# A change to a kernel

A Trainium2 kernel in raw Bass. Each change is traced through the code before it is run; then its result is given, and at the end why.

## The inputs

From the reference program:

~~~python
D_MODEL = 1024
BATCH = 1
SEQ = 512
DEPTH = 2
N_MEM = 256
EPS = 1e-6
HEAD_DIM = 128
RET_HEADS = D_MODEL // (2 * HEAD_DIM)
RET_DK = HEAD_DIM
RET_DV = HEAD_DIM
RET_CHUNK = 128
ROPE_BASE = 10000.0
HG_HEADS = D_MODEL // (2 * HEAD_DIM)
HG_DK = HEAD_DIM
HG_DV = HEAD_DIM
HG_CHUNK = 64
F_FLOOR = 1e-6
DSA_HEADS = D_MODEL // HEAD_DIM
DSA_HD = HEAD_DIM
DSA_BRANCHES = ((128, 1), (512, 4), (2048, 16))
DSA_BLOCK = 128
REL_BUCKETS = 32
REL_MAX_DIST = 2048
XA_HEADS = 4
XA_HD = D_MODEL // XA_HEADS
D_FF = ((8 * D_MODEL // 3 + 127) // 128) * 128
CONV_W = 3
N_EVEN = (DEPTH + 1) // 2
N_ODD = DEPTH // 2
EV_SIZES = (RET_HEADS * RET_DK, RET_HEADS * RET_DK, RET_HEADS * RET_DV, RET_HEADS * RET_DV,
            HG_HEADS * HG_DK, HG_HEADS * HG_DK, HG_HEADS * HG_DV, HG_HEADS * HG_DV)
EV_IN = sum(EV_SIZES)
EV_OUT = RET_HEADS * RET_DV + HG_HEADS * HG_DV
OD_IN = 3 * DSA_HEADS * DSA_HD
OD_OUT = DSA_HEADS * DSA_HD
CTX_LEN = 256
GRID_W = 64
A_GROUPS = 4
def setup_inputs(seed=0):
    out = dict(first_inputs(seed))
    for name, value in second_inputs(seed + 1).items():
        if name != "x":
            out[name + "_2"] = value
    return out
def setup_inputs(seed=0):
    import zlib
    import numpy as np
    out = dict(_drawn_inputs(seed))
    spreads = {}
    factors = {'ev_ret_norm_g': 4.965,
     'ev_hg_norm_g': 4.69,
     'od_q_norm_g': 8.0,
     'od_k_norm_g': 8.0,
     'xa_norm_g': 8.0,
     'xa_mem_norm_g': 8.0,
     'xa_q_norm_g': 8.0,
     'xa_k_norm_g': 8.0,
     'ffn_conv_b': 6.347,
     'norm_mix_w_2': 3.115,
     'norm_ffn_w_2': 3.083,
     'ab_sgu_norm_w_2': 8.0,
     'ab_sgu_b_2': 8.0,
     'ab_rel_bias_2': 8.0,
     'cd_decay_w_fwd_2': 4.219,
     'cd_decay_b_fwd_2': 22.373,
     'cd_decay_w_bwd_2': 3.999,
     'cd_decay_b_bwd_2': 22.876,
     'cd_head_norm_w_2': 8.0}
    for name, (base, spread) in spreads.items():
        noise = np.random.default_rng([zlib.crc32(name.encode()), seed]).standard_normal(out[name].shape)
        drawn = base * np.exp(spread * noise) if base else spread * noise
        out[name] = jnp.asarray(drawn.astype(out[name].dtype))
    for name, factor in factors.items():
        out[name] = (out[name] * factor).astype(out[name].dtype)
    return out
~~~

## The kernel

This version passes the check below. Parts that the changes do not touch are left out, as marked.

~~~python
from contextlib import ExitStack
import numpy as np
import concourse.bass as bass
from concourse import mybir
F32 = mybir.dt.float32
F32R = mybir.dt.float32r
I32 = mybir.dt.int32
ALU = mybir.AluOpType
ACT = mybir.ActivationFunctionType
AX = mybir.AxisListType
P = 128
D = 1024
KD = D // P
SEQ = 512
SIDE = 256
TX = SEQ // P
TS = SIDE // P
TALL = TX + TS
ALL = SEQ + SIDE
# ... lines 20 to 30 left out
GRID_W = 64
N_BUCKETS = 32
WIN = 14
# ... lines 34 to 54 left out
        same = (s >> (lv + 1)) == (t >> (lv + 1))
# ... lines 56 to 104 left out
    plan, at = {}, 0
# ... lines 106 to 109 left out
class Kernel:
    def __init__(self, nc, ctx, ins, out):
        self.nc, self.ins, self.out = nc, ins, out
# ... lines 113 to 116 left out
        self.MT = nc.alloc_sbuf_tensor_at("MT", [P, KD, SIDE], F32, offset=base + TX * D * 4)
# ... lines 118 to 148 left out
        self.ps = ctx.enter_context(nc.psum_tensor("ps", [P, 8, BANK], F32))
# ... lines 150 to 153 left out
        self.signals, self.latest, self.entry, self.lane = {}, {"main": {}, "lane": {}}, {}, None
# ... lines 155 to 173 left out
    def operands(self):
# ... lines 175 to 177 left out
        def pair(kk, a, b):
            if a < SEQ:
                return [self.slots[:, home[kk], i, a:b] for i in range(2)]
            at = kk % 2 * SIDE - SEQ
# ... lines 182 to 206 left out
        at = 2 * KD * SEQ + (s - RING) * KD * P
# ... lines 208 to 286 left out
        self.k, self.engine, self.key, self.lane, self.total, self.base, self.held, self._handle = k, engine, key, lane, 0, 0, 0, None
# ... lines 288 to 294 left out
    def up(self, by):
        self.total += by
        if self.engine != "dma":
            self.k.latest[self.lane][self.engine] = (self.handle, self.total)
        return self.handle, by
def stage_sems(k, stage, *names, counts=None):
    lane = "main" if counts is None else "lane"
    lanes = ["main"] if k.lane else ["main", "lane"]
# ... lines 303 to 309 left out
        engine, what = name.split(":")
# ... lines 311 to 328 left out
    def up(self, by):
        return self.shared.up(by)
# ... lines 331 to 333 left out
        self.at = {e: 0.0 for e in self.bodies}
# ... lines 335 to 379 left out
    I, first = k.ins, {}
    def begin(name):
        first[name] = len(k.chunks)
    tiles = lambda w: w.rearrange("(k p) n -> p k n", p=P)
# ... lines 384 to 418 left out
        gate, up = I["ffn_w_in"][l][:, 0:D_FF], I["ffn_w_in"][l][:, D_FF:2 * D_FF]
# ... lines 420 to 451 left out
    before = lambda g, who: sum(owner(x) == who for x in range(g))
    s_mm_done, s_dve_freed, s_act_freed, s_dve_chain, s_act_chain = stage_sems(k, name, "pe:mm_done", "dve:dve_freed", "act:act_freed", "dve:dve_chain", "act:act_chain")
    block = k.block
    bank = lambda g: k.ps[:, banks[g % nb], :]
# ... lines 456 to 486 left out
def norm_transpose(k, name, tiles, scale, shift, end):
# ... lines 488 to 495 left out
    width = lambda g: SEQ if g < KD else SIDE
    place_of = lambda g: slice(0, SEQ) if g < KD else slice(SEQ, ALL)
    bank = lambda g: k.ps[:, g % nx, :] if g < KD else k.ps[:, 4 + (g - KD) // 2, (g % 2) * SIDE:(g % 2 + 1) * SIDE]
# ... lines 499 to 626 left out
    operands = k.operands()
# ... lines 628 to 632 left out
    of = [[g for g, x in enumerate(groups) if x[0] == i] for i in range(n)]
    owner = (lambda g: "act") if act_fn else (lambda g: "dve" if rows or g % 2 == 0 else "act")
    before = lambda g, who: sum(owner(x) == who for x in range(g))
# ... lines 636 to 737 left out
def project_rows(k, name, first, ncols, kt, tiles, evac, evac_on="both", y=None, loads=(), square=False, flow=True,
# ... lines 739 to 744 left out
    owner = {"both": lambda g: "dve" if g % 2 == 0 else "act", "act": lambda g: "act",
             "dve": lambda g: "dve"}[evac_on]
    before = lambda g, who: sum(owner(x) == who for x in range(g))
# ... lines 748 to 762 left out
    bank = lambda g: k.ps[:, banks[g % nb], :]
    slot = lambda q, j: KQ * (q % 2) + j
    operands = k.operands()
# ... lines 766 to 849 left out
def project_token(k, name, first, ncols, dst, tiles, act_fn=None, loads=(), scaled=None, **where):
# ... lines 851 to 855 left out
    return project_rows(k, name, first, ncols, KD, tiles, evac, "act" if act_fn else "both", loads=loads, **where)
# ... lines 857 to 862 left out
    sums = k.ps[:, 0:4, :]
# ... lines 864 to 994 left out
    bank = lambda c, t: k.ps[:, bank_of(c, t), :]
# ... lines 996 to 1148 left out
        self.bank, self.value, self.xn = bank, value, xn
# ... lines 1150 to 1156 left out
        at = lambda base: self.k.modT[self.l][:, base + kk, i:i + 1]
# ... lines 1158 to 1194 left out
class SideNorm:
    def __init__(self, k, name, l, which, added, rows, banks):
# ... lines 1197 to 1200 left out
        self.turn = Turn(k, name, "side", l, which,
                         lambda g: k.ps[:, banks[g // 2 % 2], g % 2 * SIDE:(g % 2 + 1) * SIDE],
                         lambda g: rows[:, 4 + g % 4, 0:SIDE],
# ... lines 1204 to 1254 left out
    two = lambda x: x.rearrange("p (a b) -> p a b", a=2)
    turn = Turn(k, name, "x", l, which, lambda g: k.ps[:, main_banks[TX + g % 4], :], lambda g: rows[:, 8 + g % 4, 0:SEQ],
                lambda t, g: rows[:, 2 * t + g // 4, g % 4 * P:(g % 4 + 1) * P])
    halves, sums, rstd = k.stat[:, 16:24], k.stat[:, 0:TX], k.stat[:, 8:8 + TX]
# ... lines 1259 to 1418 left out
        self.k, self.after, self.banks, self.seen = k, after, banks, []
# ... lines 1420 to 1431 left out
        ins = pe.matmul(k.ps[:, self.banks[0], :], k.ones[:], k.sum_of_squares, start=True, stop=True)
# ... lines 1433 to 1457 left out
class Memory:
    def __init__(self, k, name, side, gain, squares, total, scale, after, banks):
        self.k, self.side, self.gain, self.squares, self.total, self.scale = k, side, gain, squares, total, scale
        self.after, self.banks, self.seen = after, banks, []
# ... lines 1462 to 1470 left out
    def tile(self, kk, i):
        at = kk % 2 * SIDE
        return self.k.slots[:, self.side + kk // 2, i, at:at + SIDE]
    def square(self, kk):
        return self.squares[:, kk % 2] if kk else self.total
    def tensor(self, pe, g):
# ... lines 1477 to 1482 left out
        pe.matmul(k.ps[:, self.banks[0], 0:SIDE], k.ones[:], self.total, start=True, stop=True)
# ... lines 1484 to 1489 left out
    def scalar(self, act, i):
# ... lines 1491 to 1498 left out
        if i == 4:
            act.wait_ge(*self.s_sums(1))
            act.activation(self.scale, k.ps[:, self.banks[0], 0:SIDE], ACT.Sqrt, scale=1.0 / D,
# ... lines 1502 to 1558 left out
    columns = Columns(k, name, home, gain)
# ... lines 1560 to 1639 left out
    per = len(heads[0])
    bank = lambda h: k.ps[:, base + h % 4, 0:w]
# ... lines 1642 to 1739 left out
def attention(k, name, units, nk, scores, table, v_of, width, out_of, bufs, end=0):
    L, Pb, PT = bufs
    sm = lambda what, u: k.stat[:, 16 + 8 * what + u % 8:17 + 8 * what + u % 8]
    nb = lambda it: -(-nk(it) // P)
    n = len(units)
    ev = {}
    tot = 0
    for u, (h, it) in enumerate(units):
        tot += -(-nb(it) // 4)
        ev[u] = tot
    s_scores, s_logits, s_negmax, s_exp, s_recip, s_transposed, s_pt, s_pv, s_out = stage_sems(k, name, "pe:scores", "dve:logits", "dve:negmax", "act:exp", "dve:recip", "pe:transposed", "act:pt", "pe:pv", "dve:out")
# ... lines 1751 to 1756 left out
    def _(pe):
        k.join(pe, "pe", "dve", "act", "pool")
        def do_scores(u):
            h, it = units[u]
            if u >= 2:
                pe.wait_ge(*s_logits(u - 1))
            scores(pe, h, it, [sbank(u, 0), sbank(u, 1)]).then_inc(*s_scores.up(1))
        def do_transposes(u):
            h, it = units[u]
# ... lines 1766 to 1772 left out
        def do_pv(u):
            h, it = units[u]
# ... lines 1775 to 1789 left out
    def _(dve):
        def softmax_front(u):
            h, it = units[u]
            dve.wait_ge(*s_scores(u + 1))
# ... lines 1794 to 1796 left out
            for a in range(0, w, BANK):
                b = min(w, a + BANK)
                src = sbank(u, a // BANK)[:, 0:b - a]
                tb = table(h, it, a, b) if table else None
                dst = L[:, u % 2, a:b]
# ... lines 1802 to 1808 left out
            ins.then_inc(*s_logits.up(1))
            dve.wait_ge(*s_logits(u + 1))
            dve.tensor_reduce(sm(0, u), L[:, u % 2, 0:w], AX.X, ALU.max,
                              negate=True).then_inc(*s_negmax.up(1))
        def take_out(u):
            h, it = units[u]
# ... lines 1815 to 1825 left out
    def _(act):
        def copy_pt(u):
            h, it = units[u]
# ... lines 1829 to 1835 left out
        for u in range(n + 2):
            if u < n:
                h, it = units[u]
# ... lines 1839 to 1844 left out
                act.activation(Pb[:, u % 3, 0:w], L[:, u % 2, 0:w], ACT.Exp, bias=sm(0, u),
# ... lines 1846 to 1848 left out
def attention_across(k, name, units, nk, scores, table, v_of, chunks, bufs, first, ready, values, homes):
    L, Pb, PT, diag = bufs
    sm = lambda what, u: k.stat[:, 16 + 8 * what + u % 8:17 + 8 * what + u % 8]
    nb = lambda u: -(-nk(units[u][1]) // P)
    n = len(units)
    s_scores, s_logits, s_negmax, s_exp, s_recip, s_diag, s_turned, s_pt, s_pv, s_hi, s_lo = stage_sems(
        k, name, "pe:scores", "dve:logits", "dve:negmax", "act:exp", "dve:recip", "dve:diag", "pe:transposed", "act:pt",
# ... lines 1856 to 1858 left out
    sbank = lambda u: k.ps[:, u % 2, 0:nk(units[u][1])]
# ... lines 1860 to 1862 left out
    read = s_logits if table else s_exp
# ... lines 1864 to 1867 left out
    def _(pe):
# ... lines 1869 to 1878 left out
        def mix(u):
            h, it = units[u]
# ... lines 1881 to 1893 left out
        for u in range(n + 3):
            if u < n:
# ... lines 1896 to 1899 left out
                if u % TX == 0:
                    pe.wait_ge(*ready[units[u][0]])
                scores(pe, *units[u], sbank(u)).then_inc(*s_scores.up(1))
# ... lines 1903 to 1905 left out
                mix(u - 3)
    @block.vector
    def _(dve):
        def largest(u):
            h, it = units[u]
            dve.wait_ge(*s_scores(u + 1))
            src = sbank(u)
            if table:
                if u >= 2:
                    dve.wait_ge(*s_exp(u - 1))
                src = L[:, u % 2, 0:nk(it)]
                dve.tensor_tensor(src, sbank(u), table(h, it), ALU.add).then_inc(*s_logits.up(1))
                dve.wait_ge(*s_logits(u + 1))
            dve.tensor_reduce(sm(0, u), src, AX.X, ALU.max, negate=True).then_inc(*s_negmax.up(1))
        def weights(u):
            dve.wait_ge(*s_exp(u + 1))
            dve.reciprocal(sm(2, u), sm(1, u)).then_inc(*s_recip.up(1))
            dve.wait_ge(*s_recip(u + 1))
            if u >= 2:
                dve.wait_ge(*s_turned(u - 1))
            dve.tensor_scalar(diag[:, u % 2], k.ident, sm(2, u), None, ALU.mult).then_inc(*s_diag.up(1))
        def low(h):
            for c in range(chunks):
                m = chunks * h + c
                dve.wait_ge(*s_hi(m + 1))
                dve.tensor_tensor(k.slots[:, homes[m], 1, :], k.ps[:, obank(h, c), :],
                                  k.slots[:, homes[m], 0, :].bitcast(F32), ALU.subtract).then_inc(*s_lo.up(1))
        for u in range(n + 4):
            if u < n:
                largest(u)
            if 1 <= u <= n:
                weights(u - 1)
            if u == n:
                k.lo_until(dve, first + 2)
            if u >= 7 and u % TX == 3:
                low(u // TX - 1)
    @block.scalar
    def _(act):
        def copy_pt(u):
            act.wait_ge(*s_turned(u + 1))
            if u >= 2:
                act.wait_ge(*s_pv(u - 1))
            act.copy(PT[:, u % 2, 0:nb(u), :].rearrange("p a b -> p (a b)"), tbank(u)).then_inc(*s_pt.up(1))
        def high(h):
            act.wait_ge(*s_pv(TX * h + TX))
            for c in range(chunks):
                act.copy(k.slots[:, homes[chunks * h + c], 0, :], k.ps[:, obank(h, c), :]).then_inc(*s_hi.up(1))
        for u in range(n + 4):
            if u < n:
                act.wait_ge(*s_negmax(u + 1))
                if u >= 3:
                    act.wait_ge(*s_turned(u - 2))
                if u >= 8:
                    act.wait_ge(*s_recip(u - 7))
                src = L[:, u % 2, 0:nk(units[u][1])] if table else sbank(u)
                act.activation(Pb[:, u % 3, 0:nk(units[u][1])], src, ACT.Exp, bias=sm(0, u),
                               accum_out=sm(1, u)).then_inc(*s_exp.up(1))
            if u == n:
                k.hi_until(act, first + 2)
            if 2 <= u <= n + 1:
                copy_pt(u - 2)
            if u >= 7 and u % TX == 3:
                high(u // TX - 1)
    k.bank_free, k.h_ready = {}, {}
    for b in range(2):
        k.bank_free[b], k.bank_free[2 + b] = read(n - 1 + b), s_pt(n - 1 + b)
    for h in range(heads):
        for c in range(chunks):
            k.bank_free[obank(h, c)] = s_lo(chunks * h + c + 1)
    return [(k.slot(homes[m]), s_lo(m + 1)) for m in range(chunks * heads)]
def attention_pairs(k, name, units, wide, scores, table, v_of, out_of, bufs, end=0):
    L, Pb, PT, diag, recips = bufs
    sm = lambda what, u: k.stat[:, 16 + 16 * what + 2 * (u % 8):18 + 16 * what + 2 * (u % 8)]
    n = len(units)
    off, w = (SEQ, ALL) if wide else (0, SIDE)
    nb = w // P
    turns = 2 * nb // 4
    per = max(it for _, it in units) + 1
    s_scores, s_side, s_logits, s_negmax, s_exp, s_recip, s_diag, s_turned, s_pt, s_ptd, s_pv, s_recips, s_out = stage_sems(
        k, name, "pe:scores", "act:side", "dve:logits", "dve:negmax", "act:exp", "dve:recip", "dve:diag", "pe:transposed",
# ... lines 1986 to 1992 stand in the diff
    @block.sync
    def _(sp):
        k.stream(sp, end)
    @block.tensor
    def _(pe):
# ... lines 1998 to 2007 stand in the diff
                pe.wait_ge(*s_exp(2 * (u - 1)))
            for j in range(2):
                ins = scores(pe, *units[u], j, xbanks(u)[:, j], SEQ, ALL)
            ins.then_inc(*s_scores.up(1))
        def turn_tiles(u):
            for g in range(turns):
                pe.wait_ge(*s_exp(2 * u + 1 + (g > 0 or not wide)))
                if turns * u + g >= 2:
                    pe.wait_ge(*copied(*divmod(turns * u + g - 2, turns)))
                for x in range(4 * g, 4 * g + 4):
                    ins = pe.transpose(tile(u, x), Pb[:, u % 3, x * P:(x + 1) * P], k.ident)
                ins.then_inc(*s_turned.up(1))
        def mix(u):
            p, it = units[u]
            pe.wait_ge(*s_pt((turns - 1 if wide else 1) * (u + 1)))
            if wide:
                pe.wait_ge(*s_ptd(u + 1))
            pe.wait_ge(*s_diag(u + 1))
            if it == 0 and p:
                pe.wait_ge(*s_out(p))
            a = it * P
            for kt in range(nb):
                for j in range(2):
                    pe.matmul(k.ps[64 * j:64 * j + 64, 6, a:a + P], v_of(2 * p + j, kt), PT[:, u % 2, j * nb + kt, :],
                              start=kt == 0, stop=kt == nb - 1)
            for j in range(2):
                ins = pe.matmul(k.ps[64 * j:64 * j + 64, 7, a:a + P], k.ones[:, 0:64], diag[:, u % 3, j, :], start=True,
                                stop=True)
            ins.then_inc(*s_pv.up(1))
        for u in range(n + 3):
            if u < n:
                score(u)
            if 2 <= u <= n + 1:
                turn_tiles(u - 2)
            if u >= 3:
                mix(u - 3)
    @block.vector
# ... lines 2045 to 2059 stand in the diff
            dve.wait_ge(*s_exp(2 * u + 2))
            dve.reciprocal(sm(2, u), sm(1, u)).then_inc(*s_recip.up(1))
            dve.wait_ge(*s_recip(u + 1))
            if u >= 3:
                dve.wait_ge(*s_pv(u - 2))
            dve.tensor_tensor(diag[:, u % 3], ap(k.ident, 0, [[0, 2], [1, P]]), ap(sm(2, u), 0, [[1, 2], [0, P]]),
                              ALU.mult).then_inc(*s_diag.up(1))
        def copy_pt(u):
            dve.wait_ge(*s_turned(turns * (u + 1)))
            if u >= 2:
                dve.wait_ge(*s_pv(u - 1))
            dve.tensor_copy(PT[:, u % 2, 8:12].rearrange("p a b -> p (a b)"), tbank(u, 2)).then_inc(*s_ptd.up(1))
        def take_out(p):
            dve.wait_ge(*s_recips(p + 1))
            dve.tensor_tensor(out_of(p), k.ps[:, 6, 0:per * P], recips[:, p % 2, 0:per * P],
                              ALU.mult).then_inc(*s_out.up(1))
        for u in range(n + 4):
            if u < n:
                largest(u)
            if u >= 4 and (u - 3) % per == 0:
                take_out((u - 3) // per - 1)
            if 1 <= u <= n:
                weights(u - 1)
            if wide and 2 <= u <= n + 1:
                copy_pt(u - 2)
    @block.scalar
    def _(act):
        def copy_pt(u, g):
            if u >= 2 and g == 0:
                act.wait_ge(*s_pv(u - 1))
            act.wait_ge(*s_turned(turns * u + g + 1))
            act.copy(PT[:, u % 2, 4 * g:4 * g + 4].rearrange("p a b -> p (a b)"), tbank(u, g)).then_inc(*s_pt.up(1))
        def weights(u):
            act.wait_ge(*s_negmax(u + 1))
            if u >= 3:
                act.wait_ge(*s_turned(turns * (u - 2)))
            if u >= 8:
                act.wait_ge(*s_recip(u - 7))
            for j in range(2):
                src = both(L[:, u % 2], ALL)[:, j] if wide else xbanks(u)[:, j]
                act.activation(Pb[:, u % 3, j * w:(j + 1) * w], src, ACT.Exp, bias=sm(0, u)[:, j:j + 1],
                               accum_out=sm(1, u)[:, j:j + 1]).then_inc(*s_exp.up(1))
        def sums(p):
            act.wait_ge(*s_pv(per * (p + 1)))
            if p >= 2:
                act.wait_ge(*s_out(p - 1))
            act.copy(recips[:, p % 2, 0:per * P], k.ps[:, 7, 0:per * P]).then_inc(*s_recips.up(1))
        for u in range(n + 4):
# ... lines 2108 to 2114 stand in the diff
            if 2 <= u <= n + 1:
                copy_pt(u - 2, 0)
            if 1 <= u <= n:
                weights(u - 1)
            if wide and 2 <= u <= n + 1:
                copy_pt(u - 2, 1)
def turn(k, name, O, nf, tiles, dst, end=0):
    def mm(pe, m, bank):
        for t in range(tiles):
            ins = pe.transpose(bank[:, t * P:(t + 1) * P], O[:, t, m * P:(m + 1) * P], k.ident)
        return ins
    pipeline(k, name, nf, mm, lambda who, e, m, bank, link: take(who, e, dst(m), bank[:, 0:tiles * P]), end)
class Arena:
    def __init__(self, k, base=None):
        self.t = k.arena[:] if base is None else base
        self.at = 0
        self.size = self.t.shape[1]
    def __call__(self, *dims):
        n = int(np.prod(dims))
        v = self.t[:, self.at:self.at + n]
        self.at += n
        assert self.at <= self.size, (self.at, self.size)
        if len(dims) == 2:
            v = v.rearrange("p (a b) -> p a b", a=dims[0])
        if len(dims) == 3:
            v = v.rearrange("p (a b c) -> p a b c", a=dims[0], b=dims[1])
        return v
def setup(k):
    I = k.ins
    s_cols, s_loaded, s_filled, *s_x = stage_sems(k, "setup", "dma:cols", "dma:loaded", "dve:filled",
                                                  *(f"dma:pair{i}" for i in range(4)))
    columns = Columns(k, "setup", list(range(KD)), lambda m: k.col("mix_g0", m))
    block = k.block
    x = I["xT"].rearrange("(k p) n -> p k n", p=P)
    @block.sync
    def _(sp):
        sp.dma_start(k.cols[:], I["cols"]).then_inc(*s_cols.up(16))
        for i in range(4):
            sp.dma_start(k.XT[:, 2 * i:2 * i + 2], x[:, 2 * i:2 * i + 2]).then_inc(*s_x[i].up(16))
            if i == 0:
                k.stream(sp, -1)
        sp.dma_start(k.perms[:], I["ident"]).then_inc(*s_loaded.up(16))
        k.loading(s_cols(16))
        k.loading(s_loaded(16))
        k.stream(sp, 0)
    @block.scalar
    def _(act):
        act.wait_ge(*s_cols(16))
        for i in range(4):
            act.wait_ge(*s_x[i](16))
            for m in (2 * i, 2 * i + 1):
                columns.high(act, m)
            if i == 0:
                k.hi_until(act, 1)
            else:
                for m in (2 * i - 2, 2 * i - 1):
                    columns.square(act, m)
        for m in (KD - 2, KD - 1):
            columns.square(act, m)
    @block.vector
    def _(dve):
        dve.memset(k.ones[:], 1.0)
        dve.memset(k.stat[:], 0.0)
        dve.memset(k.eps[:, 0:1], EPS)
        dve.memset(k.eps[:, 1:2], float(np.log(SIDE ** -0.5)))
        dve.memset(k.eps[:, 2:3], float(np.log(P ** -0.5))).then_inc(*s_filled.up(1))
        dve.wait_ge(*s_filled(1))
        dve.wait_ge(*s_cols(16))
        for i in range(4):
            dve.wait_ge(*s_x[i](16))
            for m in (2 * i, 2 * i + 1):
                columns.low(dve, m)
            if i == 0:
                k.lo_until(dve, 1)
            else:
                for m in (2 * i - 2, 2 * i - 1):
                    if m:
                        columns.add(dve, m)
        for m in (KD - 2, KD - 1):
            columns.add(dve, m)
# ... lines 2195 to 2219 left out
def rotary(k, name, tiles, table, bufs, banks=tuple(range(8))):
    cos, sin, rot = table[:, 0:SEQ], table[:, SEQ:2 * SEQ], table[:, 2 * SEQ:2 * SEQ + P]
    def mm(pe, g, bank):
        return pe.matmul(bank, rot, tiles[g], start=True, stop=True)
# ... lines 2224 to 2228 left out
    pipeline(k, name, len(tiles), mm, evac, 0, owner=lambda g: "dve", banks=banks)
def retention_core(k, q, kk, v, decay, scs, y):
    n = 4
    s_scored, s_pv, s_decayed, s_out = stage_sems(k, "ret", "pe:scores", "pe:pv", "dve:logits", "act:out")
    block = k.block
    at = lambda j: sum(SEQ - i * P for i in range(j))
# ... lines 2235 to 2523 left out
def even_mixer(k, W):
    scales = Scales(k, "ev_scale", 1, (6, 7))
    rows = (lambda a, b: k.scale[:, a:b], scales)
    A, S = Arena(k), Arena(k, k.region(8, 4))
    side = k.X[:, TX:TALL, :].rearrange("p t d -> p (t d)")
    n, six, two = 4, (0, 1, 2, 3, 4, 5), (6, 7)
    hq, f, key, hv = A(n, SEQ), A(n, SEQ), A(n, SEQ), A(TX, 512)
    rq, rk, rv = A(n, SEQ), A(n, SEQ), A(TX, 512)
    at = A.at
# ... lines 2533 to 2536 left out
    A.at = at
# ... lines 2538 to 2561 left out
    over["recurrence"] = list(k.latest["main"].values())
# ... lines 2563 to 2572 left out
def memory_attention(k, W, l):
    side = k.side_home = (4, 8)[l]
    A = Arena(k)
    q, mk, mv = A(KD, SEQ), A(KD, SIDE), A(TS, D)
    Pb, PT, sq, diag = A(3, SIDE), A(2, TS, P), A(4, SEQ), A(2, P)
    rr, rr2 = A(4, SEQ), A(4, SIDE)
    side_squares, side_sum, side_scale = A(2, SIDE), A(SIDE), A(SIDE)
    row = A(640 + HEADS8 + 640)
# ... lines 2581 to 2597 left out
    head_norm(k, f"xaqn{l}", [[q[:, m] for m in h] for h in heads], SEQ, SIDE,
# ... lines 2599 to 2602 left out
    scaled = head_norm(k, f"xakn{l}", [[mk[:, m] for m in h] for h in heads], SIDE, SIDE,
# ... lines 2604 to 2607 left out
    units = [(h, it) for h in range(4) for it in range(TX)]
    def scores(pe, h, it, bank):
        for i in range(2):
            ins = pe.matmul(bank, q[:, 2 * h + i, it * P:(it + 1) * P], mk[:, 2 * h + i, :], start=i == 0, stop=i == 1)
        return ins
    mixed = attention_across(k, f"xa{l}", units, lambda it: SIDE, scores, None,
# ... lines 2614 to 2627 left out
def conv_ffn(k, W, l):
    k.side_home = None
    scales = Scales(k, f"ffn_scale{l}", 0, (7,))
    operands = k.operands()
    A = Arena(k)
# ... lines 2633 to 2646 left out
    bank = lambda four: k.ps[:, 5 + four % 2, 0:P]
# ... lines 2648 to 2805 left out
def odd_mixer(k, W):
# ... lines 2807 to 2809 left out
    A = Arena(k)
    q, kk_, v = A(KD, SEQ), A(KD, SEQ), A(TX, D)
    U, mult, L, rr2 = A(HEADS8, SEQ), A(SEQ), A(2, SEQ), A(4, SEQ)
# ... lines 2813 to 2831 left out
    head_norm(k, "odqn", [[q[:, h]] for h in range(8)], SEQ, P, lambda h, i: k.col("odq"),
              scale_log=k.eps[:, 2:3], sq=L, rr=lambda n: rr[:, 4 * n:4 * n + 4],
# ... lines 2834 to 2836 left out
    scaled = head_norm(k, "odkn", [[kk_[:, h]] for h in range(8)], SEQ, P, lambda h, i: k.col("odk"),
              sq=L, rr=lambda n: rr2 if n == 0 else rr[:, 0:4], ready=k_ready,
              pace={"pe": [1 / 3, 2 / 3], "act": [0.4, 0.4], "dve": [0.4, 0.7]})
    lane.end()
    H = Arena(k, spare)
    PT, Pb, diag = H(2, TX, P), H(3, SEQ), H(2, P)
    units = [(h, it) for h in range(8) for it in range(TX)]
    mixed = attention_across(k, "od", units, lambda it: (it + 1) * P,
# ... lines 2845 to 2847 left out
                     lambda h, kt, c: v[:, kt, h * P:(h + 1) * P], 1, (L, Pb, PT, diag), W["od_out"], scaled,
# ... lines 2849 to 2852 left out
    at = lambda base: lambda part, kk: k.modT[l][:, base + kk, 0 if part == "x" else 1:1 if part == "x" else 2]
# ... lines 2854 to 2912 left out
def na_table(k, table, cmask, banks):
# ... lines 2914 to 2917 left out
    bank = lambda g: k.ps[:, banks[g % 2], 0:w]
    half = lambda g: table[:, g // 2, g % 2 * WIN // 2:(g % 2 + 1) * WIN // 2, :]
# ... lines 2920 to 2938 left out
def ab_mixer(k, W):
    mod_norm(k, "ab_norm", list(range(TALL)), 0, 0, W["ab_u"])
    A = Arena(k)
    y, kk_, v = A(KD, ALL), A(4, ALL), A(TALL, 512)
    at = A.at
# ... lines 2944 to 2951 left out
    A.at = at
    table, cmask, diag = A(HEADS8, WIN, GRID_W), A(GRID_W), A(3, 2, P)
# ... lines 2954 to 2960 left out
    early_loads(k, "na", [(cmask, k.ins["colmask"])] + na_rows(k, table.rearrange("p h j c -> p h (j c)")))
    lane.all_to(13)
    lane.span = (13, 19)
    na_table(k, table, cmask, low)
    lane.end()
    H = Arena(k, k.scratch_sb[:])
    L, Pb, PT, recips = H(2, 2 * ALL), H(3, 2 * ALL), H(2, 2 * TALL, P), H(2, SEQ)
    def scores(first):
        def one(pe, p, it, j, bank, a, b):
            r = slice(64 * j, 64 * j + 64)
            return pe.matmul(bank, q[r, p, first + it * P:first + (it + 1) * P], kk_[r, p, a:b], start=True, stop=True)
        return one
    attention_pairs(k, "na", [(p, it) for p in range(4) for it in range(TX)], True, scores(0),
                    lambda p, it: table[:, 2 * p:2 * p + 2, 6 - 2 * it:14 - 2 * it, :].rearrange("p h j c -> p h (j c)"),
                    lambda h, kt: v[:, kt, h * 64:(h + 1) * 64], lambda p: q[:, p, 0:SEQ], (L, Pb, PT, diag, recips))
    attention_pairs(k, "cx", [(p, it) for p in range(4) for it in range(TS)], False, scores(SEQ), None,
                    lambda h, kt: v[:, TX + kt, h * 64:(h + 1) * 64], lambda p: q[:, p, SEQ:ALL], (L, Pb, PT, diag, recips),
                    end=W["mix_out0"])
    A.at = at
# ... lines 2980 to 2989 left out
    bank = lambda x: k.ps[:, banks[x % 2], :]
# ... lines 2991 to 3084 left out
def gla_core(k, qk, cum, v, consts, bufs, entry, end):
# ... lines 3086 to 3164 left out
    def _(act):
# ... lines 3166 to 3172 left out
        def turn_out(pair, back):
# ... lines 3174 to 3179 left out
            act.copy(kdT[:, back, 4:6].rearrange("p a b -> p (a b)"), k.ps[:, 1, 0:SIDE]).then_inc(*s_turned_out.up(1))
# ... lines 3181 to 3261 left out
def cd_mixer(k, W, norm):
    A = Arena(k)
    al, v, g, qk = A(4, ALL), A(TALL, 512), A(4, SEQ), A(4, ALL)
    now, start, later, ft = A(P), A(ALL), A(P).bitcast(I32), A(TX, 512)
    at = A.at
    a_low, decw, rope, tmp = A(ALL), A(512), A(2 * SEQ + P), A(4 * ALL)
    A.at = at
# ... lines 3269 to 3291 left out
    H = Arena(k, k.scratch_sb[:])
# ... lines 3293 to 3304 left out
    A.at = 4 * ALL + TALL * 512 + 4 * SEQ
# ... lines 3306 to 3309 left out
def swiglu(k, W, l, norm=None):
    tiles = list(range(TALL if l == 0 else TX))
# ... lines 3312 to 3314 left out
    A = Arena(k)
# ... lines 3316 to 3327 left out
    gate_of = lambda m, part: k.ps[:, 3 * (m % 2), :] if part == 0 else k.ps[:, 3 * (m % 2) + 2, 0:SIDE]
    up_of = lambda m, part: k.ps[:, 3 * (m % 2) + 1, :] if part == 0 else k.ps[:, 3 * (m % 2) + 2, SIDE:2 * SIDE]
# ... lines 3330 to 3401 left out
def final_norm(k):
    A = Arena(k)
# ... lines 3404 to 3486 left out
    ins = {n[3:]: nc.dram_tensor(n, a.shape, mybir.dt.from_np(a.dtype), kind="ExternalInput").ap()
           for n, a in arrays.items()}
# ... lines 3489 to 3492 left out
~~~

## The check

Each version is built for the chip and then run in the instruction-level simulator with its race detector on. The run must end, and the outputs must be finite and agree with the reference within bounds. A version can fail by a data race, a semaphore race, a deadlock, NaN or inf, wrong values, a read of memory that it has not written, or a refusal by the build. The simulator fills memory that was never written with NaN and refuses most reads of bytes that still belong to an earlier tile.

## Change 1, to the kernel above

~~~diff
--- before.py
+++ after.py
@@ -1986,7 +1986,8 @@
         "act:pt", "dve:pt_dve", "pe:pv", "act:recips", "dve:out")
     block = k.block
     both = lambda x, m: x.rearrange("p (h n) -> p h n", h=2)[:, :, 0:m]
-    xbanks = lambda u: k.ps[:, 2:4, 0:SIDE] if wide else k.ps[:, 2 * (u % 2):2 * (u % 2) + 2, 0:SIDE]
+    main = lambda u, j: k.ps[:, (0, 1, 3)[(2 * u + j) % 3], :]
+    xbanks = lambda u: k.ps[:, 2, :].rearrange("p (h n) -> p h n", h=2) if wide else k.ps[:, 2 * (u % 2):2 * (u % 2) + 2, 0:SIDE]
     tbank = lambda u, g: k.ps[:, 4 + (turns * u + g) % 2, :]
     copied = lambda u, g: s_ptd(u + 1) if g == 2 else s_pt(2 * u + g + 1 if wide else u + 1)
     tile = lambda u, x: tbank(u, x // 4)[:, x % 4 * P:(x % 4 + 1) * P]
@@ -1998,10 +1999,10 @@
         k.join(pe, "pe", "dve", "act", "pool")
         def score(u):
             if wide:
-                if u:
-                    pe.wait_ge(*s_logits(u))
                 for j in range(2):
-                    ins = scores(pe, *units[u], j, k.ps[:, j, :], 0, SEQ)
+                    if 2 * u + j >= 3:
+                        pe.wait_ge(*s_logits(2 * u + j - 2))
+                    scores(pe, *units[u], j, main(u, j), 0, SEQ).then_inc(*s_scores.up(1))
                 if u:
                     pe.wait_ge(*s_side(u))
             elif u >= 2:
@@ -2045,15 +2046,17 @@
     def _(dve):
         def largest(u):
             p, it = units[u]
-            dve.wait_ge(*s_scores(u + 1))
             if wide:
                 if u >= 2:
                     dve.wait_ge(*s_exp(2 * (u - 1)))
-                dve.tensor_tensor(both(L[:, u % 2], SEQ), k.ps[:, 0:2, :], table(p, it), ALU.add).then_inc(*s_logits.up(1))
-                dve.wait_ge(*s_logits(u + 1))
+                for j in range(2):
+                    dve.wait_ge(*s_scores(3 * u + j + 1))
+                    dve.tensor_tensor(both(L[:, u % 2], SEQ)[:, j], main(u, j), table(p, it)[:, j], ALU.add).then_inc(*s_logits.up(1))
+                dve.wait_ge(*s_logits(2 * u + 2))
                 dve.wait_ge(*s_side(u + 1))
                 src = both(L[:, u % 2], w)
             else:
+                dve.wait_ge(*s_scores(u + 1))
                 src = xbanks(u)
             dve.tensor_reduce(sm(0, u), src, AX.X, ALU.max, negate=True).then_inc(*s_negmax.up(1))
         def weights(u):
@@ -2108,7 +2111,7 @@
             if u >= 4 and (u - 3) % per == 0:
                 sums((u - 3) // per - 1)
             if wide and u < n:
-                act.wait_ge(*s_scores(u + 1))
+                act.wait_ge(*s_scores(3 * u + 3))
                 if u >= 2:
                     act.wait_ge(*s_exp(2 * (u - 1)))
                 act.copy(both(L[:, u % 2], ALL)[:, :, SEQ:ALL], xbanks(u)).then_inc(*s_side.up(1))
~~~

### Trace

1. The diff, hunk by hunk.
 - Lambdas: `main(u, j)` picks PSUM bank `(0, 1, 3)[(2 * u + j) % 3]`. Wide `xbanks` moves from banks 2 and 3, columns 0:256, to the two halves of bank 2.
 - `score`: the wait `s_logits(u)` goes. Each main matmul waits `s_logits(2u+j-2)` once `2u+j >= 3` and increments `s_scores` itself.
 - `largest`: one add of both heads becomes two adds, each with a scores wait `3u+j+1` and a logits increment. The closing wait becomes `2u+2`, and the narrow wait moves into `else`.
 - ACT: the side copy waits `s_scores(3u+3)`.

2. Constants. For "na", `wide` is True, so w = 768, nb = 6, turns = 3 and n = 16. For "cx", w = 256, nb = 2, turns = 1 and n = 8. Tiles go to banks 4 and 5, the mix to banks 6 and 7. Banks 0 to 3 belong to the scores, so `main` and the new `xbanks` meet no other bank of this stage.

3. Do the semaphore values agree? In wide form PE adds 1 for j=0, 1 for j=1, and 1 after the side pair by `ins.then_inc(*s_scores.up(1))`.
 - Unit 0 gives 1, 2, 3. DVE waits 1 and 2, ACT waits 3.
 - Unit 7 gives 22, 23, 24. DVE waits 22 and 23, ACT waits 24.
 - Unit 15 ends at 48, and ACT waits 48.
 - Logits reach 2u+2 after unit u, which `dve.wait_ge(*s_logits(2 * u + 2))` names; the last is 32.
 - The narrow form increments once per unit and waits `u + 1`.
 TensorE matmuls complete in program order, as the Trainium skill's tensor-engine page states, so a count names exactly one matmul. The counts hold.

4. Is a main bank overwritten before its reader ends? Index i = 2u+j takes the bank of index i-3, whose add is logits number i-2.
 - i=0 takes bank 0, i=1 bank 1, i=2 bank 3, all without a logits wait.
 - i=3 (u=1, j=1) takes bank 0 and waits logits 1, the add of i=0.
 - i=15 (u=7, j=1) takes bank 0 and waits 13, the add of i=12.
 - i=31 takes bank 1 and waits 29, the add of i=28, which was in bank 1.
 The entry to the stage is covered by `k.join(pe, "pe", "dve", "act", "pool")`, printed just above. Reuse of banks 0, 1 and 3 is ordered.

5. Is bank 2 overwritten before ACT has copied it? For u=1 PE waits `s_side(1)`, the copy of unit 0; for u=15 it waits 15. ACT reads only after scores 3u+3, the second side matmul. PE against ACT is ordered in both directions.

6. L has two slots. DVE writes slot u%2 after `s_exp(2*(u-1))`, both exponentials of unit u-2, and ACT's side copy waits for the same value. The two writers take columns 0:512 and 512:768 of each head. The reduce waits logits 2u+2 and side u+1, so both parts have landed. Removing the wide `s_scores(u + 1)` loses nothing, since each add has its own wait.

7. Could the finer waits form a cycle? PE at score(1), j=1 needs logits 1, which DVE gives from score(0) alone. At u=7, PE needs logits 12 and 13, both from unit 6. DVE's `largest(6)` needs exponentials of unit 4, made by ACT in its trip 5 after negmax 5. ACT's side copy of unit 6 needs scores 21, issued before score(7). Every edge goes to an earlier trip or to an earlier place in the same one, so no cycle is seen.

8. Shapes. `table(p, it)` is [128, 2, 512] and `[:, j]` gives [128, 512]. `both(L[:, u % 2], SEQ)[:, j]` is [128, 512], and `main` is one full bank of 512 fp32. The new `xbanks(u)` is [128, 2, 256], equal to the slice of L that `act.copy` writes. Each add has one PSUM input, within the VectorE rule. All legal.

9. Do the two side matmuls now get along in one bank? The call is `scores(pe, *units[u], j, xbanks(u)[:, j], SEQ, ALL)` for j=0 and j=1. In `one`, `r = slice(64 * j, 64 * j + 64)`, with operands `q[r, ...]` and `kk_[r, ...]`.
 - j=0 contracts partitions 0-63, so it sits in the upper row tile; it writes 128 partitions of bank 2, bytes 0 to 1023.
 - j=1 contracts partitions 64-127, the other row tile; it writes the same 128 partitions of bank 2, bytes 1024 to 2047.
 Their bytes are disjoint, and each is `start=True, stop=True`, so clearing written-bits loses no accumulated sum.

10. Is disjointness enough? The Trainium skill's PSUM page says different row tiles may not access the same bank at the same time, that software must synchronise them, and that on a bank × quadrant they raise PSUM_COLLISION at 4 or more fp32 columns. Here each writes 256 columns in all four quadrants.
 Is there a wait between them? The loop body is one call, and the only increment follows the second matmul. The waits `s_side(u)` and the logits waits stand before the loop, so nothing separates j=0 from j=1.
 In-order completion does not close this: the tensor-engine page describes matmuls in distinct row groups running concurrently, with starts about 4 ns apart. Before the change, j=0 wrote bank 2 and j=1 bank 3, so the pair never shared a bank. The conflict is followed to failure.

11. Do main banks have the same trouble? Index i and i-3 differ in j, hence in row tile: bank 0 takes j=0 at i=0 and j=1 at i=3. But logits 1 implies that matmul 0 had completed, so those writes cannot overlap. In "cx" each j keeps its own bank. `mix` writes bank 6 from two column tiles with full contraction, on disjoint partitions, which that page permits. Only the side pair is exposed.

12. Weighing. Semaphores, slots, shapes and cycles all close. The one fault is the pair of row-tile writes into bank 2, first met at unit 0 of "na" and repeated in all 16 units. The forecast is a PSUM bank conflict between two TensorE writes that nothing orders. The remaining doubt is whether the checker follows row tiles within one engine's queue; if it did not, the values would come out right.

Verdict before the run: it fails with a data race (chance of passing: 23 in 100).

### Result

The version failed with a data race.

~~~text
PsumBankConflict: PSUM bank conflict (core 0): PE WRITE(ps) and the earlier PE WRITE(ps) both use PSUM bank 2, partitions 0-31, and nothing orders them: the earlier instruction is PE instruction #8761 and engine PE is only synchronized with PE instructions through #8758. PSUM collision: two Tensor Engine matmuls from different row tiles (stationary operands at SBUF partitions 0 and 64, tiling mode 64x128) write the same PSUM bank quadrant (partitions 0-127 and 0-127) without ordering. The PE array runs different row tiles of one tiling mode concurrently; on trn2 this is NRT error 1004 (PSUM_COLLISION) at 4 or more fp32 columns per matmul and silently wrong sums at 1-2 columns.
Prior Instruction I-16495 :  PE Matmult out=[dt.float32@ps_set+1024:[[4096, 128], [1, 256]]] in=[dt.float32@arena_set+6656:[[20480, 64], [1, 256]], dt.float32@arena_set+3072:[[20480, 64], [1, 128]]] start_tensor_calc=True stop_tensor_calc=True tile_size=(64, 128) tile_position=(0, 0) 
Current Instruction I-16496 :  PE Matmult out=[dt.float32@ps_set+1280:[[4096, 128], [1, 256]]] in=[dt.float32@arena_set+1317376:[[20480, 64], [1, 256]], dt.float32@arena_set+1313792:[[20480, 64], [1, 128]]] start_tensor_calc=True stop_tensor_calc=True tile_size=(64, 128) tile_position=(64, 0)  update:S[pe_scores]++1
~~~

## Trying a fix

Step 10 found this: prior I-16495 is side head 0 (position (0, 0), ps+1024), current I-16496 head 1 (position (64, 0), ps+1280), both in bank 2. The new `xbanks` set it off. Head 0 needs its own increment, awaited on PE, with scores counts at four per unit.

~~~diff
--- before.py
+++ after.py
@@ -2009,6 +2009,9 @@
                 pe.wait_ge(*s_exp(2 * (u - 1)))
             for j in range(2):
+                if wide and j:
+                    pe.wait_ge(*s_scores(4 * u + 3))
                 ins = scores(pe, *units[u], j, xbanks(u)[:, j], SEQ, ALL)
-            ins.then_inc(*s_scores.up(1))
+                if wide or j:
+                    ins.then_inc(*s_scores.up(1))
         def turn_tiles(u):
             for g in range(turns):
@@ -2051,5 +2054,5 @@
                     dve.wait_ge(*s_exp(2 * (u - 1)))
                 for j in range(2):
-                    dve.wait_ge(*s_scores(3 * u + j + 1))
+                    dve.wait_ge(*s_scores(4 * u + j + 1))
                     dve.tensor_tensor(both(L[:, u % 2], SEQ)[:, j], main(u, j), table(p, it)[:, j], ALU.add).then_inc(*s_logits.up(1))
                 dve.wait_ge(*s_logits(2 * u + 2))
@@ -2112,5 +2115,5 @@
                 sums((u - 3) // per - 1)
             if wide and u < n:
-                act.wait_ge(*s_scores(3 * u + 3))
+                act.wait_ge(*s_scores(4 * u + 4))
                 if u >= 2:
                     act.wait_ge(*s_exp(2 * (u - 1)))
~~~

Unit u now counts 4u+1 and 4u+2 for its main matmuls, 4u+3 and 4u+4 for its side pair. PE waits 4u+3, given by an earlier instruction, so no cycle arises, and head 1 starts after head 0 has completed. The narrow form still adds one per unit. The last wide count is 64. The remaining risk is a hidden second fault or an unprinted use of these counts; both look small. Chance of passing: 90 in 100.

The patched version passed the check.

The run confirms that the wait clears the bank conflict and that the four-per-unit counts agree; the patched version was not run on a chip. The patch cures the fault and keeps the three main banks. It gives up the overlap of the two side matmuls. "Head 0 needs its own increment" is too strong: separate banks for the two row tiles would also do. The narrow form already has them.

## Why change 1 failed

The deciding rule stands in the Trainium skill's PSUM page and in the message: different row tiles of one tiling mode may not write one bank quadrant unordered, even at disjoint columns. Before the change `k.ps[:, 2:4, 0:SIDE]` protected these lines, since it gave each head its own bank. A chip would be harmed: by that page and the message, 4 or more columns raise error 1004, and these write 256.

The trace in hindsight. The forecast was right. Step 10 decided it, with step 9 supplying the two row tiles and their byte ranges. Step 7 has one false detail: "PE needs logits 12 and 13, both from unit 6". Logits 12 is the add of index 11, which is unit 5 with j=1; only 13, index 12, is unit 6. The dependency still points to earlier work, so the finding is unchanged, and the patched version, which keeps those logits waits, ran to its end. The failing result settles the doubt in step 12: the checker does follow row tiles inside one engine's queue. Whether the values would otherwise have come out right was not run. Steps 4 and 11 lean on `k.join`, whose body is left out, for the stage's entry.

To carry over. When a change packs two matmul outputs into one PSUM bank, check the start partitions of their operands: different row tiles of one tiling mode writing the same quadrants need a wait or an explicit drain between them or separate banks, even if the columns are disjoint.
